# A change to a kernel

A Trainium2 kernel in raw Bass. Each change is traced through the code before it is run; then its result is given, and at the end why.

## The inputs

From the reference program:

~~~python
D_MODEL = 1024
BATCH = 1
SEQ = 1024
DEPTH = 1
N_META = 16
BLOCK = 128
META_PAD = BLOCK - N_META
CONV_CH = 256
CONV_K = 31
POOL_CH = 256
POOL_WINDOWS = (2, 4, 8, 16)
POOL_GROUPS = 4
POOL_GC = POOL_CH // POOL_GROUPS
POOL_OUT = D_MODEL // POOL_GROUPS
ATT_HEADS = 4
HEAD_DIM = 128
ATT_W = ATT_HEADS * HEAD_DIM
N_BRANCH = 3
D_IN = 2 * CONV_CH + POOL_CH + 3 * ATT_W + N_BRANCH * D_MODEL
D_FF = 3 * D_MODEL
FFN_K = 3
EPS = 1e-6
kernel_name = "hybrid_conv_pool_stickbreak_gated"
_drawn_inputs = setup_inputs
def setup_inputs(seed: int = 0) -> dict:
    key = jax.random.key(seed)
    ks = jax.random.split(key, 24)
    L = DEPTH
    return {
        "x": jax.random.normal(ks[0], (BATCH, SEQ, D_MODEL), jnp.float32),
        "meta": jax.random.normal(ks[1], (N_META, D_MODEL), jnp.float32),
        "norm1": 1.0 + 0.02 * jax.random.normal(ks[2], (L, D_MODEL), jnp.float32),
        "w_in": _w(ks[3], (L, D_MODEL, D_IN), D_MODEL),
        "conv_dw_w": _w(ks[4], (L, CONV_K, CONV_CH), CONV_K),
        "conv_dw_b": 0.02 * jax.random.normal(ks[5], (L, CONV_CH), jnp.float32),
        "conv_ln_g": 1.0 + 0.02 * jax.random.normal(ks[6], (L, CONV_CH), jnp.float32),
        "conv_ln_b": 0.02 * jax.random.normal(ks[7], (L, CONV_CH), jnp.float32),
        "w_conv_out": _w(ks[8], (L, CONV_CH, D_MODEL), CONV_CH),
        "b_conv_out": 0.02 * jax.random.normal(ks[9], (L, D_MODEL), jnp.float32),
        "w_pool_grp": _w(ks[10], (L, POOL_GROUPS, POOL_GC, POOL_OUT), POOL_GC),
        "pool_scale": 1.0 + 0.02 * jax.random.normal(ks[11], (L, D_MODEL), jnp.float32),
        "w_attn_out": _w(ks[12], (L, ATT_W, D_MODEL), ATT_W),
        "w_o": _w(ks[13], (L, D_MODEL, D_MODEL), D_MODEL),
        "norm2": 1.0 + 0.02 * jax.random.normal(ks[14], (L, D_MODEL), jnp.float32),
        "w_up": _w(ks[15], (L, D_MODEL, 2 * D_FF), D_MODEL),
        "ffn_dw_w": _w(ks[16], (L, FFN_K, 2 * D_FF), FFN_K),
        "ffn_dw_b": 0.02 * jax.random.normal(ks[17], (L, 2 * D_FF), jnp.float32),
        "w_down": _w(ks[18], (L, D_FF, D_MODEL), D_FF),
        "final_norm": 1.0 + 0.02 * jax.random.normal(ks[19], (D_MODEL,), jnp.float32),
    }
def setup_inputs(seed=0):
    import zlib
    import numpy as np
    out = dict(_drawn_inputs(seed))
    spreads = {}
    factors = {'norm1': 3.889,
     'conv_dw_b': 23.767,
     'conv_ln_g': 60.136,
     'conv_ln_b': 64.0,
     'b_conv_out': 46.184,
     'pool_scale': 6.392,
     'norm2': 13.122,
     'ffn_dw_b': 12.816,
     'final_norm': 8.053}
    for name, (base, spread) in spreads.items():
        noise = np.random.default_rng([zlib.crc32(name.encode()), seed]).standard_normal(out[name].shape)
        drawn = base * np.exp(spread * noise) if base else spread * noise
        out[name] = __import__('jax').numpy.asarray(drawn.astype(out[name].dtype))
    for name, factor in factors.items():
        out[name] = (out[name] * factor).astype(out[name].dtype)
    return out
~~~

## The kernel

This version passes the check below. Parts that the changes do not touch are left out, as marked.

~~~python
import concourse.bass as bass
from concourse import mybir
from contextlib import ExitStack
def hybrid_trunk_kernel(nc, x, meta, norm1, w_in, conv_dw_w, conv_dw_b, conv_ln_g, conv_ln_b, w_conv_out,
                        b_conv_out, w_pool_grp, pool_scale, w_attn_out, w_o, norm2, w_up, ffn_dw_w,
                        ffn_dw_b, w_down, final_norm, out):
    f32, f32r = mybir.dt.float32, mybir.dt.float32r
    ALU, ACT = mybir.AluOpType, mybir.ActivationFunctionType
    COPY = ACT.Copy
    P = 128
    SEQ, DM = x.shape[1], x.shape[2]
    NMETA = meta.shape[0]
    T = NMETA + SEQ
    KC = DM // P
    NT = -(-T // P)
    TP = NT * P
    REST = T - (NT - 1) * P
    TAPS, CONV = conv_dw_w.shape[1], conv_dw_w.shape[2]
    CC = CONV // P
    GRPS, GC, GOUT = w_pool_grp.shape[1:]
    POOLC = GRPS * GC
# ... lines 22 to 24 left out
    HEADS = ATTW // DH
    FF = w_down.shape[1]
    FC = FF // P
    FTAPS = ffn_dw_w.shape[1]
# ... lines 29 to 33 left out
    GROUPS = [(i, 3) for i in range(0, NT, 3)]
    THIRD = [(i * P, min(ni * P, T - i * P)) for i, ni in GROUPS]
    NU = len(THIRD)
    TW = THIRD[0][1]
    QW = T // 4
    TILES = [(i, n) for i in range(T // QW) for n in reversed(range((QW * (i + 1) - 2) // P + 1))]
# ... lines 40 to 46 left out
    VGROUPS = [(i, 3) for i in reversed(range(0, NT, 3))]
    C_N1, C_N2, C_BC, C_PS = 0, KC, 2 * KC, 3 * KC
    C_CB = 4 * KC
    C_LG, C_LB = C_CB + CC, C_CB + 2 * CC
    C_CW = C_CB + 3 * CC
    C_FW = C_CW + TAPS * CC
    C_FB = C_FW + FTAPS * 2 * FC
    NCOL = C_FB + 2 * FC
    SLOT_Q0 = 2 * CC
    SLOT_ATT = SLOT_Q0 + 3
    SLOT_MIX = SLOT_ATT + 3 * (HEADS - 1) + POOLC // P
    SLOT_OUT = SLOT_MIX + 4 * KC
    SLOT_FFN = SLOT_OUT + KC
    HALF_SLOTS = 6 + KC // 2
    SLOT_END = SLOT_FFN + 2 * FC + FC // 3 * (KC // 2)
    UNIT_Q0 = NU * SLOT_Q0
    UNIT_ATT = UNIT_Q0 + 3 * NU
    UNIT_MIX = UNIT_ATT + NU * HEADS + NU * (SLOT_MIX - SLOT_ATT)
    UNIT_OUT = UNIT_MIX + 2 * NU * 3 * KC
    UNIT_FFN = UNIT_OUT + NU * KC
    HALF_UP, HALF_DOWN = 6 * NU, NU * KC
    HALF_UNITS = HALF_UP + HALF_DOWN
    DVE_MIX = UNIT_MIX
# ... lines 70 to 75 stand in the diff
        return UNIT_ATT + (4 * NU) * h
    def slot_left(n):
        if n < SLOT_Q0:
            return 2 * NU * (n // 2 + 1) - 1 + n % 2
        if n < SLOT_ATT:
            return UNIT_Q0 + NU * (n - SLOT_Q0 + 1)
        if n < SLOT_MIX:
            h = min((n - SLOT_ATT) // 3, HEADS - 1)
            return unit_att(h) + NU + NU * (n - slot_att(h, 0) + 1)
        if n < SLOT_OUT:
# ... lines 86 to 94 stand in the diff
        return KC * fillers(h) * min(idx, FILL_STEPS) // FILL_STEPS
    def fill_ended(h, idx):
        return range(fill_bound(h, idx - 1) // KC, fill_bound(h, idx) // KC) if idx >= 1 else range(0)
# ... lines 98 to 106 left out
    B = 4
    ctx = ExitStack()
    with ctx:
        base = [-(-nc.sbuf_base // 32) * 32]
        def place(name, shape, dtype, at):
            return nc.alloc_sbuf_tensor_at(name, shape, dtype, offset=at)
        def take(name, shape, dtype=f32):
# ... lines 114 to 116 left out
            at = base[0]
            base[0] += -(-n // 32) * 32
            return place(name, shape, dtype, at)
        ident = take("ident", [P, P])
        ones = take("ones", [P, P])
        neg_tri = take("neg_tri", [P, P], f32r)
        neg_rest = take("neg_rest", [P, P], f32r)
        cols = take("cols", [P, NCOL])
        eps = take("eps", [P, 1])
# ... lines 126 to 130 left out
        HN = base[0]
        hn_hi = take("hn_hi", [P, KC, T], f32r)
        hn_lo = take("hn_lo", [P, KC, T], f32r)
        ATT = base[0]
        att_hi = take("att_hi", [P, HEADS, T], f32r)
        att_lo = take("att_lo", [P, HEADS, T], f32r)
        R = base[0]
        U, UP = T * B, TP * B
# ... lines 139 to 177 left out
        R_MIX = R + 11 * U + KC * P * B
        mixed = place("mixed", [P, KC, T], f32, R_MIX)
        win = [place(f"win{s}", [P, LEFT + T], f32, R_MIX + s * (LEFT + T) * B) for s in range(2)]
        sq_cv = place("sq_cv", [P, CC, TW], f32, R_MIX + 2 * (LEFT + T) * B)
        std_cv = place("std_cv", [P, T], f32, R_MIX + 2 * (LEFT + T) * B + CC * TW * B)
        assert R_MIX + 2 * (LEFT + T) * B + CC * TW * B + U <= R_CV
        mix_hi = place("mix_hi", [P, KC, T], f32r, HN)
        mix_lo = place("mix_lo", [P, KC, T], f32r, HN + KC * U)
        x_again = place("x_again", [P, NT - 1, DM], f32, ATT)
        h2 = place("h2", [P, KC, T], f32, R)
        x_last = place("x_last", [P, DM], f32, R + 8 * U)
        sq_h = place("sq_h", [P, T], f32, R + 9 * U)
# ... lines 190 to 196 stand in the diff
        final_g = place("final_g", [P, DM], f32, ATT + 2 * UW * B + 4 * U)
        assert 2 * UW * B + 4 * U + DM * B <= 8 * U
        RING = 6
        g_hi = place("g_hi", [P, RING, T], f32r, R + 8 * U)
        g_lo = place("g_lo", [P, RING, T], f32r, R + 14 * U)
        sq_out = [place(f"sq_out{s}", [P, DM], f32, HN + s * DM * B) for s in range(2)]
        y_out = [place(f"y_out{s}", [P, DM], f32, HN + (2 + s) * DM * B) for s in range(3)]
        psum = ctx.enter_context(nc.psum_tensor("psum", [P, 8, 512], f32))
        PZ, PU, PO = [3, 4], [5, 6], 7
        def sem(name):
            return ctx.enter_context(nc.semaphore(name))
# ... lines 208 to 234 left out
        w_lo_done = sem("w_lo_done")
        unit_done = sem("unit_done")
        act_freed = sem("act_freed")
# ... lines 238 to 268 left out
        win_chain = sem("win_chain")
        pooled_ready = sem("pooled_ready")
        mix_chain = sem("mix_chain")
# ... lines 272 to 278 stand in the diff
        ssum_done = sem("ssum_done")
        ss2_done = sem("ss2_done")
# ... lines 281 to 286 stand in the diff
        tap_chain = sem("tap_chain")
        conv_done = sem("conv_done")
        gelu_done = sem("gelu_done")
# ... lines 290 to 394 left out
        def _(e):
            def split_lo(n):
                s = n % 2
                e.wait_ge(w_hi_done, n + 1)
                e.tensor_tensor(wl[s][:, :, :], raw[s][:, :, :], wh[s][:, :, :].bitcast(f32), ALU.subtract)\
                    .then_inc(w_lo_done, 1)
            def split_lo_at(s, n, tiles=KC):
                e.wait_ge(w_hi_done, n + 1)
                e.tensor_tensor(wl[s][:, 0:tiles, :], raw[s][:, 0:tiles, :], wh[s][:, 0:tiles, :].bitcast(f32),
                                ALU.subtract).then_inc(w_lo_done, 1)
# ... lines 405 to 448 left out
            for h in range(HEADS):
# ... lines 450 to 452 left out
                for idx in range(NS):
# ... lines 454 to 459 left out
                    e.tensor_tensor(a_lo[t % 2][:, :], att_w[t % 2][:, :], a_hi[t % 2][:, :].bitcast(f32),
                                    ALU.subtract).then_inc(a_split, 1)
                    lo_pieces(t)
            for t in range(STEPS, STEPS + 5):
# ... lines 464 to 477 stand in the diff
                for i in range(2 * chunks - 2):
                    split_lo_at(i % 2, n + i)
                for m in range(KC // 2):
                    split_lo_at(m % 2, n + (2 * chunks - 2 + m), 6)
                for i in range(2 - tail):
                    split_lo_at(i % 2, n + (2 * chunks - 2 + KC // 2 + i))
            with e.Fori(0, FC // 6 - 1) as it:
                for half in range(2):
                    split_half(it * (2 * HALF_SLOTS) + (SLOT_FFN + 4 + half * HALF_SLOTS), 3)
# ... lines 487 to 490 left out
        def _(e):
            raw_count = [0, 0]
            def split_hi(n, tiles=KC, dmas=1):
                s = n % 2
                raw_count[s] += 16 * dmas
                e.wait_ge(raw_in[s], raw_count[s])
                if n >= 2:
                    e.wait_ge(unit_done, slot_left(n - 2))
                e.activation(wh[s][:, 0:tiles, :], raw[s][:, 0:tiles, :], COPY).then_inc(w_hi_done, 1)
            def split_hi_at(s, left, raw_value, tiles=KC):
                e.wait_ge(raw_in[s], raw_value)
                e.wait_ge(unit_done, left)
                e.activation(wh[s][:, 0:tiles, :], raw[s][:, 0:tiles, :], COPY).then_inc(w_hi_done, 1)
# ... lines 504 to 517 left out
            def hn_hi_group(g):
                c0, cn = THIRD[g]
                for k in range(KC):
# ... lines 521 to 524 left out
                    e.activation(hn_hi[:, k, c0:c0 + cn], psum[:, 3 + n % 4, 0:cn], COPY,
                                 scale=cols[:, C_N1 + k:C_N1 + k + 1]).then_inc(hn_hi_done, 1)
            def token_stats(g):
                i0, ni = GROUPS[g]
# ... lines 529 to 646 left out
            def splits_mix(c, which):
                left = c * (6 * NU) + (UNIT_MIX + (NU * (which + 1) if which < 3 else 6 * NU))
                if which == 0:
                    split_hi_at(0, left, c * 32 + (RAW_MIX[0] + 16))
                if which == 1:
                    e.wait_ge(raw_in[1], c * 48 + (RAW_MIX[1] + 32))
                    e.wait_ge(unit_done, left)
                    e.activation(wh[1][:, 0:HEADS + CC, :], raw[1][:, 0:HEADS + CC, :], COPY)
                    e.activation(raw[1][:, HEADS + CC, :], pool_w[:, bass.ds(c, 1), :].rearrange("p a n -> p (a n)"),
                                 COPY)
                    e.activation(wh[1][:, HEADS + CC, :], pool_w[:, bass.ds(c, 1), :].rearrange("p a n -> p (a n)"),
                                 COPY).then_inc(w_hi_done, 1)
                if which == 2:
                    split_hi_at(0, left, c * 32 + (RAW_MIX[0] + 32))
                if which == 3:
                    split_hi_at(1, left, c * 48 + (RAW_MIX[1] + 48))
# ... lines 663 to 675 left out
            for tt, (t0, tw) in enumerate(THIRD):
                e.wait_ge(var_done, tt + 1)
                e.activation(std_cv[:, t0:t0 + tw], psum[:, (PU[1], PO, PZ[0])[tt], 0:tw], ACT.Sqrt,
                             scale=1.0 / CONV, bias=eps[:, :]).then_inc(stdc_done, 1)
# ... lines 680 to 686 left out
            splits_mix(0, 2)
            e.wait_ge(yc_done, CC)
            for cc in range(CC):
                e.activation(cv[:, cc, :], cv[:, cc, :], ACT.Silu, scale=cols[:, C_LG + cc:C_LG + cc + 1],
                             bias=cols[:, C_LB + cc:C_LB + cc + 1]).then_inc(silu_done, 1)
            for cc in range(CC):
# ... lines 693 to 751 stand in the diff
                if not isinstance(ch, int) or tile_n >= 2:
                    e.wait_ge(conv_done, tile_n - 1)
                if (not isinstance(ch, int) or ch >= 2) and which == 0:
# ... lines 755 to 767 stand in the diff
                e.activation(g[:, :], g[:, :], ACT.Gelu_apprx_tanh).then_inc(gelu_done, 1)
                e.wait_ge(prod_done, ch + 1)
                e.activation(g_hi[:, e6 % RING, :], acc[2 * (e6 % 2) + 1][:, :], COPY).then_inc(g_hi_done, 1)
            def half_body(it6, half, chunks, total_it, last=False):
                u0 = total_it * (2 * HALF_UNITS) + (UNIT_FFN + 2 * NU + half * HALF_UNITS)
                r0 = [total_it * (16 * HALF_SLOTS) + (RAW_FFN[s] + 16 + half * 8 * HALF_SLOTS) for s in range(2)]
                count = 2 * chunks + KC // 2
                for i in range(chunks):
                    e6 = 3 * half + 1 + i
                    for which in range(2):
                        up_tile(it6 + e6, e6, which, u0 + NU * (2 * i + which))
                        s = 2 * i + which
                        split_hi_at(which, u0 + NU * (s + 1), r0[which] + 16 * (s // 2 + 1),
                                    KC if s + 2 < 2 * chunks else 6)
                    gelu_and_hi(it6 + e6, e6)
                for m in range(KC // 2):
                    s = 2 * chunks + m
                    if last and m >= KC // 2 - 2:
# ... lines 786 to 794 stand in the diff
                    half_body(it * 6, half, 3, it)
            it = FC // 6 - 1
            half_body(it * 6, 0, 3, it)
            half_body(it * 6, 1, 2, it, last=True)
            def std_out(i):
                e.wait_ge(mso_done, i + 1)
                e.activation(stat[:, NT + i:NT + i + 1], stat[:, NT + i:NT + i + 1], ACT.Sqrt).then_inc(stdo_done, 1)
            for i in range(SEQ // P):
# ... lines 803 to 805 left out
                e.activation(sq_out[i % 2][:, :].rearrange("p (a n) -> p a n", a=2), psum[:, 2 * (i % 4):2 * (i % 4) + 2, :],
                             ACT.Square, accum_out=stat[:, i:i + 1]).then_inc(sso_done, 1)
# ... lines 808 to 811 left out
        def _(e):
# ... lines 813 to 817 left out
            def norm_group(g):
                i0, ni = GROUPS[g]
# ... lines 820 to 829 left out
            def hn_lo_group(g):
                c0, cn = THIRD[g]
# ... lines 832 to 849 left out
            def conv_tap(i):
# ... lines 851 to 853 left out
                src = glu[:, c, tap + half * T // 2:tap + (half + 1) * T // 2]
# ... lines 855 to 980 left out
            for c in range(CC):
# ... lines 982 to 984 left out
                while w_ < lo_w:
                    dst = win[flip]
# ... lines 987 to 989 left out
                dst = win[flip]
# ... lines 991 to 1003 left out
            for tt, (t0, tw) in enumerate(THIRD):
                e.wait_ge(stdc_done, tt + 1)
                e.reciprocal(std_cv[:, t0:t0 + tw], std_cv[:, t0:t0 + tw]).then_inc(rstdc_done, 1)
            e.wait_ge(rstdc_done, NU)
            for cc in range(CC):
                e.tensor_tensor(cv[:, cc, :], cv[:, cc, :], std_cv[:, :], ALU.mult).then_inc(yc_done, 1)
            for cc in range(CC):
# ... lines 1011 to 1020 stand in the diff
                        e.wait_ge(act_freed, c * (3 * NU) + 3 * NU)
                    e.wait_ge(unit_done, u + 1)
                    e.tensor_tensor(g2, psum[:, 0, 0:tw], g2, ALU.mult).then_inc(dve_freed, 1)
                    e.wait_ge(unit_done, u + 2)
                    e.scalar_tensor_tensor(out=g1, in0=psum[:, 1, 0:tw], scalar=ps, in1=g1,
                                           op0=ALU.mult, op1=ALU.mult).then_inc(dve_freed, 1)
                    e.wait_ge(dve_freed, c * (3 * NU) + (DVE_MIX + 3 * tt + 2))
                    e.tensor_tensor(g1, g1, g2, ALU.add).then_inc(mix_chain, 1)
                    e.wait_ge(unit_done, u + 3)
                    e.scalar_tensor_tensor(out=g0, in0=psum[:, 2, 0:tw], scalar=bc, in1=g0,
                                           op0=ALU.add, op1=ALU.mult).then_inc(dve_freed, 1)
                    e.wait_ge(dve_freed, c * (3 * NU) + (DVE_MIX + 3 * tt + 3))
# ... lines 1033 to 1085 stand in the diff
            def conv3(ch, e6, which):
                j = ch + which * FC
                tile_n = 2 * ch + which
                a_ = acc[2 * (e6 % 2) + which]
                e.wait_ge(act_freed, tile_n * NU + (ACT_FFN + NU))
                w1 = cols[:, bass.ds(j + (C_FW + 2 * FC), 1)]
                w0 = cols[:, bass.ds(j + C_FW, 1)]
                e.scalar_tensor_tensor(out=a_[:, :], in0=up[which][:, 1:1 + T], scalar=w1, in1=a_[:, :],
                                       op0=ALU.mult, op1=ALU.add).then_inc(tap_chain, 1)
                e.wait_ge(tap_chain, tile_n + 1)
                e.scalar_tensor_tensor(out=a_[:, :], in0=up[which][:, 0:T], scalar=w0, in1=a_[:, :],
                                       op0=ALU.mult, op1=ALU.add).then_inc(conv_done, 1)
            def product(ch, e6):
                g, v = acc[2 * (e6 % 2)], acc[2 * (e6 % 2) + 1]
                e.wait_ge(gelu_done, ch + 1)
                e.wait_ge(conv_done, 2 * ch + 2)
                e.tensor_tensor(v[:, :], g[:, :], v[:, :], ALU.mult).then_inc(prod_done, 1)
            def product_lo(ch, e6):
                v = acc[2 * (e6 % 2) + 1]
                e.wait_ge(g_hi_done, ch + 1)
                e.tensor_tensor(g_lo[:, e6 % RING, :], v[:, :], g_hi[:, e6 % RING, :].bitcast(f32), ALU.subtract)\
                    .then_inc(g_done, 1)
            def down(u, m):
                for tt, (t0, tw) in enumerate(THIRD):
                    e.wait_ge(unit_done, u + (NU * m + tt + 1))
                    e.tensor_tensor(h2[:, m, t0:t0 + tw], h2[:, m, t0:t0 + tw], psum[:, NU * (m % 2) + tt, 0:tw],
                                    ALU.add).then_inc(dve_freed, 1)
            def half_body(it, half, chunks):
                u = it * (2 * HALF_UNITS) + (UNIT_FFN + 2 * NU + half * HALF_UNITS + 2 * NU * chunks)
                for i in range(chunks):
                    e6 = 3 * half + 1 + i
                    ch = it * 6 + e6
                    conv3(ch, e6, 0)
                    conv3(ch, e6, 1)
# ... lines 1120 to 1122 left out
                    product(ch, e6)
                    if spread:
                        down(u, 1)
                    product_lo(ch, e6)
                for m in range(2 if chunks == 3 else 0, KC):
                    down(u, m)
            conv3(0, 0, 0)
            conv3(0, 0, 1)
            product(0, 0)
            product_lo(0, 0)
            with e.Fori(0, FC // 6 - 1) as it:
                half_body(it, 0, 3)
                half_body(it, 1, 3)
            half_body(FC // 6 - 1, 0, 3)
            half_body(FC // 6 - 1, 1, 2)
            def finish(i):
                e.wait_ge(stdo_done, i + 1)
                e.reciprocal(stat[:, NT + i:NT + i + 1], stat[:, NT + i:NT + i + 1]).then_inc(rstdo_done, 1)
# ... lines 1141 to 1145 left out
                e.scalar_tensor_tensor(out=y_out[i % 3][:, :].rearrange("p (a n) -> p a n", a=2),
                                       in0=psum[:, 2 * (i % 4):2 * (i % 4) + 2, :], scalar=stat[:, NT + i:NT + i + 1],
                                       in1=final_g[:, :].rearrange("p (a n) -> p a n", a=2),
                                       op0=ALU.mult, op1=ALU.mult).then_inc(y_done, 1)
# ... lines 1150 to 1157 left out
        def _(e):
# ... lines 1159 to 1163 left out
            def tiles(s, ks, rhs, tt, bank, j0=0, ks_rhs=None):
                t0, tw = THIRD[tt]
                for k in ks:
                    last = passes(psum[:, bank, 0:tw], (wh[s][:, k, :], wl[s][:, k, :]),
                                  (rhs[0][:, k, t0:t0 + tw], rhs[1][:, k, t0:t0 + tw]),
                                  start=k == 0, stop=k == KC - 1)
                return last
            hn = (hn_hi, hn_lo)
            e.wait_ge(params_in, 16 * 11)
            e.wait_ge(ident_set, 5)
            at = 0
# ... lines 1175 to 1178 left out
            def xn_transposes(g):
                i0, ni = GROUPS[g]
# ... lines 1181 to 1348 left out
            for pc in range(CC):
                with e.Fori(max(1, pc * KC // CC), (pc + 1) * KC // CC) as c:
                    for br in range(3):
# ... lines 1352 to 1400 stand in the diff
                    if s < 2:
                        e.wait_ge(dve_freed, downs + (NU * (s - 2) + tt + 1))
                    else:
                        e.wait_ge(act_freed, ups + (NU * (s - 2) + tt + 1))
                    last = tiles(s % 2, range(KC), hn, tt, NU * (s % 2) + tt)
                    last.then_inc(unit_done, 1)
            def half_body(it, half, chunks):
                n0 = it * (2 * HALF_SLOTS) + (SLOT_FFN + 2 + half * HALF_SLOTS)
# ... lines 1409 to 1413 left out
                for m in range(KC):
                    s = (m // 2) % 2
                    if m % 2 == 0:
                        e.wait_ge(w_lo_done, n0 + (2 * chunks + m // 2 + 1))
                    for tt, (t0, tw) in enumerate(THIRD):
                        if m < 2:
                            e.wait_ge(act_freed, ups + (NU * (2 * chunks - 2 + m) + tt + 1))
                        else:
                            e.wait_ge(dve_freed, dns + (NU * (m - 2) + tt + 1))
                        for k in range(3):
                            r = (3 * half + k) % RING
                            last = passes(psum[:, NU * (m % 2) + tt, 0:tw],
# ... lines 1426 to 1441 stand in the diff
            half_body(FC // 6 - 1, 0, 3)
            half_body(FC // 6 - 1, 1, 2)
            e.wait_ge(dve_freed, DVE_FFN + HALF_DOWN * (FC // 3))
# ... lines 1445 to 1470 left out
~~~

## The check

Each version is built for the chip and then run in the instruction-level simulator with its race detector on. The run must end, and the outputs must be finite and agree with the reference within bounds. A version can fail by a data race, a semaphore race, a deadlock, NaN or inf, wrong values, a read of memory that it has not written, or a refusal by the build. The simulator fills memory that was never written with NaN and refuses most reads of bytes that still belong to an earlier tile. The race detector takes semaphore waits and drains, with what follows from them, as order. Queue order serves between TensorE's matmuls and transposes, except in the row-tile case below; on another engine it does not order a compute instruction's write after an earlier compute instruction's read, whatever the distance. It also counts as data races, when nothing orders them, two engines on one PSUM bank and 32-partition quadrant, reads included; two matmuls from different row tiles of one tiling mode into one bank and quadrant; and two Pool instructions in which different Q7 cores both read or both write the same 16 partitions, the cores being counted from each operand's start partition. A wait on an engine's compute instruction covers its earlier compute instructions. Most reads of SBUF or PSUM bytes last written under another tensor's name are refused, padding included.

## Change 1, to the kernel above

~~~diff
--- before.py
+++ after.py
@@ -70,6 +70,11 @@
     DVE_FFN = DVE_MIX + 3 * NU * KC
     ACT_OUT = 3 * NU * KC
     ACT_FFN = ACT_OUT + NU * KC
+    OUT_ORDER = [(m, tt) for tt in range(NU) for m in (0, 1)] + \
+                [(m, tt) for m in range(2, KC - 2) for tt in range(NU)] + \
+                [(m, tt) for tt in range(NU) for m in (KC - 2, KC - 1)]
+    TAIL = NU * (KC - 2)
+    EARLY = KC // 2
     def slot_att(h, j):
         return SLOT_ATT + 3 * h + j
     def unit_att(h):
@@ -86,9 +91,9 @@
             c, j = divmod(n - SLOT_MIX, 4)
             return UNIT_MIX + 6 * NU * c + (NU * (j + 1) if j < 3 else 6 * NU)
         if n < SLOT_FFN:
-            return UNIT_OUT + (2 * NU - 1 + n - SLOT_OUT if n < SLOT_OUT + 2 else NU * (n - SLOT_OUT + 1))
+            return UNIT_OUT + OUT_ORDER.index((n - SLOT_OUT, NU - 1)) + 1
         assert n < SLOT_FFN + 2
-        return UNIT_FFN + NU * (n - SLOT_FFN + 1)
+        return UNIT_FFN + 2 * NU - 1 + n - SLOT_FFN
     def fillers(h):
         return 3 * NU if h < HEADS - 1 else NU * (POOLC // P)
     def fill_bound(h, idx):
@@ -190,7 +195,8 @@
         sq_sum = place("sq_sum", [P, T], f32, R + 10 * U)
         R_T4 = R_MIX
         rstd2 = place("rstd2", [P, T], f32, R_T4)
-        scaled = [place(f"scaled{s}", [P, 512], f32, R_T4 + U + s * 2048) for s in range(2)]
+        scaled = [place(f"scaled{s}", [P, TW], f32, R_T4 + U + s * TW * B) for s in range(5)]
+        sq_last = place("sq_last", [P, T], f32, R_T4 + U + 5 * TW * B)
         UW = -(-(FTAPS - 1 + T) // 8) * 8
         up = [place(f"up{s}", [P, UW], f32, ATT + s * UW * B) for s in range(2)]
         acc = [place(f"acc{s}", [P, T], f32, ATT + 2 * UW * B + s * U) for s in range(4)]
@@ -272,7 +278,7 @@
         mix_done = sem("mix_done")
         mix_hi_done = sem("mix_hi_done")
         mix_split = sem("mix_split")
-        h2_copied = sem("h2_copied")
+        mix_lo_early = sem("mix_lo_early")
         xt2_done = sem("xt2_done")
         res_done = sem("res_done")
         sqh_done = sem("sqh_done")
@@ -281,6 +287,7 @@
         std2_done = sem("std2_done")
         rstd2_done = sem("rstd2_done")
         scaled_done = sem("scaled_done")
+        scaled_pool = sem("scaled_pool")
         hn2_hi_done = sem("hn2_hi_done")
         hn2_done = sem("hn2_done")
         up_evac = sem("up_evac")
@@ -464,14 +471,32 @@
                 lo_pieces(t)
             e.wait_ge(o_evac, HEADS * (T // QW))
             e.memset(pool_w[:, :, :], 0.0).then_inc(pool_w_zeroed, 1)
-            with e.Fori(0, KC) as c:
+            def splits_of_chunk(c):
                 n = SLOT_MIX + c * 4
                 split_lo_at(0, n + 2)
                 split_lo_at(1, n + 3, HEADS + CC + 1)
                 split_lo_at(0, n + 4)
-                split_lo_at(1, n + 5)
-            for m in range(KC):
+            with e.Fori(0, KC - 1) as c:
+                splits_of_chunk(c)
+                split_lo_at(1, SLOT_MIX + c * 4 + 5)
+            splits_of_chunk(KC - 1)
+            for tt, (t0, tw) in enumerate(THIRD):
+                e.wait_ge(mix_hi_done, 2 * tt + 1)
+                e.tensor_tensor(mix_lo[:, 0:EARLY, t0:t0 + tw], mixed[:, 0:EARLY, t0:t0 + tw],
+                                mix_hi[:, 0:EARLY, t0:t0 + tw].bitcast(f32), ALU.subtract).then_inc(mix_lo_early, 1)
+                if tt == 0:
+                    split_lo(SLOT_OUT + 1)
+            for m in range(KC - 1):
                 split_lo(SLOT_OUT + 2 + m)
+            for q, (c0, cn) in enumerate(THIRD):
+                for k in range(2, KC):
+                    p_ = (KC - 2) * q + k - 2
+                    e.wait_ge(rstd2_done, q + 1)
+                    if p_ >= 3:
+                        e.wait_ge(hn2_done, (p_ - 3) // (KC - 2) * KC + 2 + (p_ - 3) % (KC - 2) + 1)
+                    e.tensor_tensor(scaled[2 + p_ % 3][:, 0:cn], h2[:, k, c0:c0 + cn], rstd2[:, c0:c0 + cn], ALU.mult)\
+                        .then_inc(scaled_pool, 1)
+            split_lo(SLOT_OUT + KC + 1)
             split_lo(SLOT_FFN + 2)
             split_lo(SLOT_FFN + 3)
             def split_half(n, chunks, tail=0):
@@ -693,59 +718,105 @@
                 e.wait_ge(silu_done, cc + 1)
                 e.activation(s_hi[:, cc, :], cv[:, cc, :], COPY).then_inc(s_hi_done, 1)
             splits_mix(0, 3)
-            with e.Fori(1, KC) as c:
+            def mix_gates(c):
                 load_branch_tiles(c)
                 e.wait_ge(mix_done, c * NU)
                 for j in range(3 * NU):
                     gate_evac(c, j)
                     if j % NU == NU - 1:
                         splits_mix(c, j // NU)
+            with e.Fori(1, KC - 1) as c:
+                mix_gates(c)
                 splits_mix(c, 3)
-            e.wait_ge(unit_done, UNIT_OUT)
+            mix_gates(KC - 1)
+            e.wait_ge(unit_done, UNIT_OUT - 3 * NU)
             for tt, (t0, tw) in enumerate(THIRD):
+                for k0, k1 in ((0, EARLY), (EARLY, KC - 1)):
+                    e.activation(mix_hi[:, k0:k1, t0:t0 + tw], mixed[:, k0:k1, t0:t0 + tw], COPY)\
+                        .then_inc(mix_hi_done, 1)
+            def mix_hi_last(tt):
+                t0, tw = THIRD[tt]
                 e.wait_ge(mix_done, NU * (KC - 1) + tt + 1)
-                for k in range(0, KC, KC // 2):
-                    e.activation(mix_hi[:, k:k + KC // 2, t0:t0 + tw], mixed[:, k:k + KC // 2, t0:t0 + tw], COPY)\
-                        .then_inc(mix_hi_done, 1)
+                e.activation(mix_hi[:, KC - 1, t0:t0 + tw], mixed[:, KC - 1, t0:t0 + tw], COPY)\
+                    .then_inc(mix_hi_done, 1)
+            mix_hi_last(0)
+            mix_hi_last(1)
+            splits_mix(KC - 1, 3)
+            mix_hi_last(2)
             raw_count[0] = RAW_MIX[0] + 32 * KC
             raw_count[1] = RAW_MIX[1] + 48 * KC
-            order = [(m, tt) for tt in range(NU) for m in range(2)]
-            def h2_copy(i, m, tt):
-                t0, tw = THIRD[tt]
+            def h2_copy(i):
+                m, (t0, tw) = OUT_ORDER[i][0], THIRD[OUT_ORDER[i][1]]
                 e.wait_ge(unit_done, UNIT_OUT + i + 1)
-                if i == 0:
-                    e.wait_ge(mix_split, 2 * NU)
                 e.activation(h2[:, m, t0:t0 + tw], psum[:, unit_bank(i), 0:tw], COPY).then_inc(act_freed, 1)
             def square_h(m):
-                spans = [(0, T)] if m < KC - 1 else THIRD
-                for q, (c0, cn) in enumerate(spans):
-                    e.wait_ge(res_done, NU * m + (NU if m < KC - 1 else q + 1))
-                    if m >= 2 and q == 0:
-                        e.wait_ge(ssum_done, m - 1)
-                    dst = sq_sum if m == 0 else sq_h
-                    e.activation(dst[:, c0:c0 + cn], h2[:, m, c0:c0 + cn], ACT.Square).then_inc(sqh_done, 1)
-            for i, (m, tt) in enumerate(order):
-                h2_copy(i, m, tt)
-            split_hi(SLOT_OUT + 2)
+                e.wait_ge(res_done, OUT_ORDER.index((m, NU - 1)) + 1)
+                if m >= 2:
+                    e.wait_ge(ssum_done, m - 1)
+                e.activation((sq_sum if m == 0 else sq_h)[:, :], h2[:, m, :], ACT.Square).then_inc(sqh_done, 1)
+            def square_tail(tt):
+                t0, tw = THIRD[tt]
+                for b_ in range(2):
+                    e.wait_ge(res_done, TAIL + 2 * tt + b_ + 1)
+                    if tt == 0 and b_ == 0:
+                        e.wait_ge(ssum_done, KC - 3)
+                    e.activation((sq_h, sq_last)[b_][:, t0:t0 + tw], h2[:, KC - 2 + b_, t0:t0 + tw], ACT.Square)\
+                        .then_inc(sqh_done, 1)
+            def std2(q):
+                c0, cn = THIRD[q]
+                e.wait_ge(ss2_done, q + 1)
+                e.activation(rstd2[:, c0:c0 + cn], psum[:, PO, 0:cn], ACT.Sqrt, scale=1.0 / DM, bias=eps[:, :])\
+                    .then_inc(std2_done, 1)
+            def hn2_hi(q, ks):
+                c0, cn = THIRD[q]
+                for k in ks:
+                    if k < 2:
+                        e.wait_ge(scaled_done, 2 * q + k + 1)
+                        src = scaled[k]
+                    else:
+                        p_ = (KC - 2) * q + k - 2
+                        e.wait_ge(scaled_pool, p_ + 1)
+                        src = scaled[2 + p_ % 3]
+                    e.activation(hn_hi[:, k, c0:c0 + cn], src[:, 0:cn], COPY,
+                                 scale=cols[:, C_N2 + k:C_N2 + k + 1]).then_inc(hn2_hi_done, 1)
+            for i in range(2 * NU):
+                if i == 2 * NU - 1:
+                    split_hi(SLOT_OUT + 2)
+                h2_copy(i)
             split_hi(SLOT_OUT + 3)
-            for m in range(2, KC):
+            for m in range(2, KC - 2):
                 for tt in range(NU):
-                    h2_copy(NU * m + tt, m, tt)
+                    h2_copy(NU * m + tt)
                 split_hi(SLOT_OUT + m + 2)
                 if m == 2:
                     square_h(0)
                 square_h(m - 1)
-            square_h(KC - 1)
-            for q, (c0, cn) in enumerate(THIRD):
-                e.wait_ge(ss2_done, q + 1)
-                e.activation(rstd2[:, c0:c0 + cn], psum[:, PZ[0] + q, 0:cn], ACT.Sqrt, scale=1.0 / DM,
-                             bias=eps[:, :]).then_inc(std2_done, 1)
-                for k in range(KC):
-                    n = q * KC + k
-                    e.wait_ge(scaled_done, n + 1)
-                    e.activation(hn_hi[:, k, c0:c0 + cn], scaled[n % 2][:, 0:cn], COPY,
-                                 scale=cols[:, C_N2 + k:C_N2 + k + 1]).then_inc(hn2_hi_done, 1)
+            h2_copy(TAIL)
+            h2_copy(TAIL + 1)
+            square_h(KC - 3)
+            e.preload_act_table_set("sqrt_and_others")
+            square_tail(0)
+            h2_copy(TAIL + 2)
+            std2(0)
+            hn2_hi(0, range(0, 4))
+            h2_copy(TAIL + 3)
+            square_tail(1)
+            split_hi(SLOT_OUT + KC)
+            h2_copy(TAIL + 4)
+            hn2_hi(0, range(4, KC))
+            split_hi(SLOT_OUT + KC + 1)
+            h2_copy(TAIL + 5)
+            square_tail(2)
+            for q in (1, 2):
+                std2(q)
+                hn2_hi(q, range(KC))
             RAW_FFN = list(raw_count)
+            def up_third(e6, which, tt, w2, bb):
+                t0, tw = THIRD[tt]
+                bank = psum[:, NU * which + tt, 0:tw]
+                e.activation(up[which][:, FTAPS - 1 + t0:FTAPS - 1 + t0 + tw], bank, COPY)
+                e.activation(acc[2 * (e6 % 2) + which][:, t0:t0 + tw], bank, ACT.Identity, scale=w2, bias=bb)\
+                    .then_inc(act_freed, 1)
             def up_tile(ch, e6, which, u):
                 j = ch + which * FC
                 tile_n = 2 * ch + which
@@ -755,13 +826,9 @@
                     e.wait_ge(g_done, ch - 1)
                 w2 = cols[:, bass.ds(j + (C_FW + (FTAPS - 1) * 2 * FC), 1)]
                 bb = cols[:, bass.ds(j + C_FB, 1)]
-                dst = acc[2 * (e6 % 2) + which]
-                for tt, (t0, tw) in enumerate(THIRD):
+                for tt in range(NU):
                     e.wait_ge(unit_done, u + (tt + 1))
-                    bank = psum[:, NU * which + tt, 0:tw]
-                    e.activation(up[which][:, FTAPS - 1 + t0:FTAPS - 1 + t0 + tw], bank, COPY)
-                    last = e.activation(dst[:, t0:t0 + tw], bank, ACT.Identity, scale=w2, bias=bb)
-                    last.then_inc(act_freed, 1)
+                    up_third(e6, which, tt, w2, bb)
             def gelu_and_hi(ch, e6):
                 g = acc[2 * (e6 % 2)]
                 e.wait_ge(conv_done, 2 * ch + 1)
@@ -786,9 +853,14 @@
                         break
                     tiles = 6 if s + 2 < count else KC
                     split_hi_at(s % 2, u0 + (2 * NU * chunks + 2 * NU * (m + 1)), r0[s % 2] + 16 * (s // 2 + 1), tiles)
-            for which in range(2):
-                up_tile(0, 0, which, UNIT_FFN + NU * which)
-                split_hi_at(which, slot_left(SLOT_FFN + which), RAW_FFN[which] + 16)
+            for u in range(2 * NU):
+                which, j = u % 2, (u % 2) * FC
+                if u == 2 * NU - 1:
+                    split_hi_at(0, slot_left(SLOT_FFN), RAW_FFN[0] + 16)
+                e.wait_ge(unit_done, UNIT_FFN + u + 1)
+                at = j + C_FW + (FTAPS - 1) * 2 * FC
+                up_third(0, which, u // 2, cols[:, at:at + 1], cols[:, C_FB + j:C_FB + j + 1])
+            split_hi_at(1, slot_left(SLOT_FFN + 1), RAW_FFN[1] + 16)
             gelu_and_hi(0, 0)
             with e.Fori(0, FC // 6 - 1) as it:
                 for half in range(2):
@@ -1011,10 +1083,11 @@
                 e.wait_ge(s_hi_done, cc + 1)
                 e.tensor_tensor(s_lo[:, cc, :], cv[:, cc, :], s_hi[:, cc, :].bitcast(f32), ALU.subtract)\
                     .then_inc(s_ready, 1)
-            def mix_chunk(c):
+            def mix_chunk(c, thirds=range(NU)):
                 bc = cols[:, bass.ds(c + C_BC, 1)]
                 ps = cols[:, bass.ds(c + C_PS, 1)]
-                for tt, (t0, tw) in enumerate(THIRD):
+                for tt in thirds:
+                    t0, tw = THIRD[tt]
                     g0, g1, g2 = (gate[:, br, t0:t0 + tw] for br in range(3))
                     u = c * (6 * NU) + (UNIT_MIX + 3 * NU + 3 * tt)
                     if tt == 0:
@@ -1033,53 +1106,79 @@
                     e.wait_ge(mix_chain, c * NU + (tt + 1))
                     e.tensor_tensor(mixed[:, bass.ds(c, 1), t0:t0 + tw].rearrange("p a n -> p (a n)"), g0, g1, ALU.add)\
                         .then_inc(mix_done, 1)
-            with e.Fori(0, KC) as c:
+            with e.Fori(0, KC - 1) as c:
                 mix_chunk(c)
-            for tt, (t0, tw) in enumerate(THIRD):
-                for b_, k in enumerate(range(0, KC, KC // 2)):
-                    e.wait_ge(mix_hi_done, 2 * tt + b_ + 1)
-                    e.tensor_tensor(mix_lo[:, k:k + KC // 2, t0:t0 + tw], mixed[:, k:k + KC // 2, t0:t0 + tw],
-                                    mix_hi[:, k:k + KC // 2, t0:t0 + tw].bitcast(f32), ALU.subtract)\
-                        .then_inc(mix_split, 1)
-            for m in range(KC):
-                for g, (c0, cn) in enumerate(THIRD):
-                    n = NU * m + g
-                    e.wait_ge(xt2_done, n + 1)
-                    e.wait_ge(act_freed, ACT_OUT + (2 * NU if m < 2 else NU * (m + 1)))
-                    e.tensor_tensor(h2[:, m, c0:c0 + cn], h2[:, m, c0:c0 + cn], psum[:, PZ[0] + n % 5, 0:cn], ALU.add)\
-                        .then_inc(res_done, 1)
+            def mix_lo_part(k0, k1, tt, hi_count):
+                t0, tw = THIRD[tt]
+                e.wait_ge(mix_hi_done, hi_count)
+                e.tensor_tensor(mix_lo[:, k0:k1, t0:t0 + tw], mixed[:, k0:k1, t0:t0 + tw],
+                                mix_hi[:, k0:k1, t0:t0 + tw].bitcast(f32), ALU.subtract).then_inc(mix_split, 1)
+            for tt in range(NU):
+                mix_chunk(KC - 1, [tt])
+                mix_lo_part(EARLY, KC - 1, tt, 2 * tt + 2)
+                mix_lo_part(KC - 1, KC, tt, 2 * NU + tt + 1)
+            def residual(i):
+                m, (t0, tw) = OUT_ORDER[i][0], THIRD[OUT_ORDER[i][1]]
+                e.wait_ge(xt2_done, i + 1)
+                e.wait_ge(act_freed, ACT_OUT + i + 1)
+                e.tensor_tensor(h2[:, m, t0:t0 + tw], h2[:, m, t0:t0 + tw], psum[:, PZ[0] + i % 5, 0:tw], ALU.add)\
+                    .then_inc(res_done, 1)
+            def sum_tail(tt):
+                t0, tw = THIRD[tt]
+                for b_ in range(2):
+                    e.wait_ge(sqh_done, KC - 2 + 2 * tt + b_ + 1)
+                    if b_ == 1:
+                        e.wait_ge(ssum_done, KC - 3 + 2 * tt + 1)
+                    elif tt == 0:
+                        e.wait_ge(ssum_done, KC - 3)
+                    e.tensor_tensor(sq_sum[:, t0:t0 + tw], sq_sum[:, t0:t0 + tw], (sq_h, sq_last)[b_][:, t0:t0 + tw],
+                                    ALU.add).then_inc(ssum_done, 1)
+            def rstd2_of(q):
+                c0, cn = THIRD[q]
+                e.wait_ge(std2_done, q + 1)
+                e.reciprocal(rstd2[:, c0:c0 + cn], rstd2[:, c0:c0 + cn]).then_inc(rstd2_done, 1)
+                e.wait_ge(rstd2_done, q + 1)
+                for k in range(2):
+                    if q >= 1:
+                        e.wait_ge(hn2_done, KC * (q - 1) + k + 1)
+                    e.tensor_tensor(scaled[k][:, 0:cn], h2[:, k, c0:c0 + cn], rstd2[:, c0:c0 + cn], ALU.mult)\
+                        .then_inc(scaled_done, 1)
+            def hn2_lo(q, ks):
+                c0, cn = THIRD[q]
+                for k in ks:
+                    src = scaled[k] if k < 2 else scaled[2 + ((KC - 2) * q + k - 2) % 3]
+                    e.wait_ge(hn2_hi_done, KC * q + k + 1)
+                    e.scalar_tensor_tensor(out=hn_lo[:, k, c0:c0 + cn], in0=src[:, 0:cn],
+                                           scalar=cols[:, C_N2 + k:C_N2 + k + 1],
+                                           in1=hn_hi[:, k, c0:c0 + cn].bitcast(f32),
+                                           op0=ALU.mult, op1=ALU.subtract).then_inc(hn2_done, 1)
+            for m in range(KC - 2):
+                for j in range(NU):
+                    residual(NU * m + j)
                 if m >= 2:
                     mm = m - 1
                     e.wait_ge(sqh_done, mm + 1)
                     if mm >= 2:
                         e.wait_ge(ssum_done, mm - 1)
                     e.tensor_tensor(sq_sum[:, :], sq_sum[:, :], sq_h[:, :], ALU.add).then_inc(ssum_done, 1)
-            for q, (c0, cn) in enumerate(THIRD):
-                e.wait_ge(sqh_done, KC - 1 + q + 1)
-                if q == 0:
-                    e.wait_ge(ssum_done, KC - 2)
-                e.tensor_tensor(sq_sum[:, c0:c0 + cn], sq_sum[:, c0:c0 + cn], sq_h[:, c0:c0 + cn], ALU.add)\
-                    .then_inc(ssum_done, 1)
-            for q, (c0, cn) in enumerate(THIRD):
-                e.wait_ge(std2_done, q + 1)
-                e.reciprocal(rstd2[:, c0:c0 + cn], rstd2[:, c0:c0 + cn]).then_inc(rstd2_done, 1)
-                e.wait_ge(rstd2_done, q + 1)
-                def lo_of(n):
-                    k = n % KC
-                    e.wait_ge(hn2_hi_done, n + 1)
-                    e.scalar_tensor_tensor(out=hn_lo[:, k, c0:c0 + cn], in0=scaled[n % 2][:, 0:cn],
-                                           scalar=cols[:, C_N2 + k:C_N2 + k + 1],
-                                           in1=hn_hi[:, k, c0:c0 + cn].bitcast(f32),
-                                           op0=ALU.mult, op1=ALU.subtract).then_inc(hn2_done, 1)
-                for k in range(KC):
-                    n = q * KC + k
-                    if n >= 2:
-                        e.wait_ge(hn2_done, n - 1)
-                    e.tensor_tensor(scaled[n % 2][:, 0:cn], h2[:, k, c0:c0 + cn], rstd2[:, c0:c0 + cn], ALU.mult)\
-                        .then_inc(scaled_done, 1)
-                    if k >= 1:
-                        lo_of(n - 1)
-                lo_of(q * KC + KC - 1)
+            residual(TAIL)
+            residual(TAIL + 1)
+            e.wait_ge(sqh_done, KC - 2)
+            e.wait_ge(ssum_done, KC - 4)
+            e.tensor_tensor(sq_sum[:, :], sq_sum[:, :], sq_h[:, :], ALU.add).then_inc(ssum_done, 1)
+            sum_tail(0)
+            residual(TAIL + 2)
+            rstd2_of(0)
+            hn2_lo(0, range(0, 4))
+            residual(TAIL + 3)
+            sum_tail(1)
+            hn2_lo(0, range(4, KC))
+            residual(TAIL + 4)
+            residual(TAIL + 5)
+            sum_tail(2)
+            for q in (1, 2):
+                rstd2_of(q)
+                hn2_lo(q, range(KC))
             for s in range(2):
                 e.memset(up[s][:, 0:FTAPS - 1], 0.0).then_inc(up_pads_set, 1)
             e.wait_ge(up_pads_set, 2)
@@ -1352,49 +1451,46 @@
                         for tt in range(NU):
                             gate_unit(c, br, tt)
                     branch_units(c, pc)
-            def out_unit(i, m, tt):
-                n = SLOT_OUT + m
-                if i < 2 * NU:
-                    for b_ in range(2):
-                        e.wait_ge(mix_split, 2 * tt + b_ + 1)
+            def out_unit(i):
+                m, tt = OUT_ORDER[i]
+                if i < 2 * NU and m == 0:
+                    e.wait_ge(mix_lo_early, tt + 1)
+                    e.wait_ge(mix_split, 2 * tt + 2)
                 if i < NU:
                     e.wait_ge(dve_freed, DVE_FFN - NU + i + 1)
                 else:
                     e.wait_ge(act_freed, ACT_OUT + i - NU + 1)
-                e.wait_ge(w_lo_done, n + 1)
+                e.wait_ge(w_lo_done, SLOT_OUT + m + 1)
                 last = tiles(m % 2, range(KC), (mix_hi, mix_lo), tt, unit_bank(i))
                 last.then_inc(unit_done, 1)
-            def x_transposes(m):
-                for g, (i0, ni) in enumerate(GROUPS):
-                    n = NU * m + g
-                    if n >= 5:
-                        e.wait_ge(res_done, n - 4)
-                    for i in range(i0, i0 + ni):
-                        if i < NT - 1:
-                            last = e.transpose(psum[:, PZ[0] + n % 5, (i - i0) * P:(i - i0 + 1) * P],
-                                               x_again[:, i, m * P:(m + 1) * P], ident[:, :])
-                        else:
-                            last = e.transpose(psum[:, PZ[0] + n % 5, (i - i0) * P:(i - i0) * P + REST], x_last[0:REST, m * P:(m + 1) * P],
-                                               ident[0:REST, 0:REST])
-                    last.then_inc(xt2_done, 1)
-            i = 0
-            for tt in range(NU):
-                for m in range(2):
-                    out_unit(i, m, tt)
-                    i += 1
+            def x_transposes(i):
+                m, (i0, ni) = OUT_ORDER[i][0], GROUPS[OUT_ORDER[i][1]]
+                if i >= 5:
+                    e.wait_ge(res_done, i - 4)
+                for tile in range(i0, i0 + ni):
+                    r, src = (P, x_again[:, tile, :]) if tile < NT - 1 else (REST, x_last[0:REST, :])
+                    at = (tile - i0) * P
+                    last = e.transpose(psum[:, PZ[0] + i % 5, at:at + r], src[:, m * P:(m + 1) * P], ident[0:r, 0:r])
+                last.then_inc(xt2_done, 1)
+            def sum_of_squares(q):
+                c0, cn = THIRD[q]
+                e.wait_ge(ssum_done, KC - 3 + 2 * q + 2)
+                if q >= 1:
+                    e.wait_ge(std2_done, q)
+                e.matmul(psum[:, PO, 0:cn], ones[:, :], sq_sum[:, c0:c0 + cn], start=True, stop=True)\
+                    .then_inc(ss2_done, 1)
+            for i in range(2 * NU):
+                out_unit(i)
             e.wait_ge(x_again_in, 64)
-            x_transposes(0)
-            x_transposes(1)
-            for m in range(2, KC):
-                for tt in range(NU):
-                    out_unit(i, m, tt)
-                    i += 1
-                x_transposes(m)
-            for q, (c0, cn) in enumerate(THIRD):
-                e.wait_ge(ssum_done, KC - 2 + q + 1)
-                e.wait_ge(res_done, NU * KC)
-                e.matmul(psum[:, PZ[0] + q, 0:cn], ones[:, :], sq_sum[:, c0:c0 + cn], start=True, stop=True)\
-                    .then_inc(ss2_done, 1)
+            for i in range(2 * NU):
+                x_transposes(i)
+            for i in range(2 * NU, NU * KC):
+                out_unit(i)
+                x_transposes(i)
+                if i == TAIL + 2:
+                    sum_of_squares(0)
+                if i == TAIL + 4:
+                    sum_of_squares(1)
             def up_tile(n, s, ups, downs):
                 e.wait_ge(w_lo_done, n + s + 1)
                 for tt in range(NU):
@@ -1426,16 +1522,17 @@
                                           (wh[s][:, 2 * k + m % 2, :], wl[s][:, 2 * k + m % 2, :]),
                                           (g_hi[:, r, t0:t0 + tw], g_lo[:, r, t0:t0 + tw]), k == 0, k == 2)
                         last.then_inc(unit_done, 1)
-            for which in range(2):
-                n = SLOT_FFN + which
-                e.wait_ge(w_lo_done, n + 1)
-                for tt in range(NU):
-                    if which == 0:
-                        e.wait_ge(hn2_done, KC * (tt + 1))
-                    if which == 0:
-                        e.wait_ge(act_freed, ACT_FFN + NU * (which - 1) + tt + 1)
-                    last = tiles(which, range(KC), hn, tt, NU * which + tt)
-                    last.then_inc(unit_done, 1)
+            for u in range(2 * NU):
+                which, tt = u % 2, u // 2
+                if tt == 0:
+                    e.wait_ge(w_lo_done, SLOT_FFN + which + 1)
+                if which == 0:
+                    e.wait_ge(hn2_done, KC * (tt + 1))
+                    e.wait_ge(act_freed, ACT_FFN - NU + tt + 1)
+                last = tiles(which, range(KC), hn, tt, NU * which + tt)
+                last.then_inc(unit_done, 1)
+                if u == 0:
+                    sum_of_squares(2)
             with e.Fori(0, FC // 6 - 1) as it:
                 half_body(it, 0, 3)
                 half_body(it, 1, 3)
~~~

### Trace

1. The diff, hunk by hunk.
 - Constants: `OUT_ORDER` (24 units), `TAIL`, `EARLY`; `slot_left` for the out and first FFN slots.
 - SBUF: five `scaled` buffers and `sq_last` on top of `mixed`.
 - Semaphores: `mix_lo_early` and `scaled_pool` added, `h2_copied` removed.
 - First engine's block (the one holding `split_lo`): last mix chunk unrolled, early `mix_lo`, `split_lo` calls reordered, `scaled[2..4]` produced.
 - ACT: last gates peeled off, `mix_hi` split up, tail squares, `std2`, `hn2_hi`, `split_hi` moved, `preload_act_table_set`, first FFN tiles interleaved.
 - DVE: `mix_lo_part`, `residual`, `sum_tail`, `rstd2_of`, `hn2_lo`.
 - PE: `out_unit`, `x_transposes` on banks 3..7, `sum_of_squares` on bank 7, first six FFN units interleaved.

2. Sizes. T = 1040, NT = 9, NU = 3, THIRD = (0,384), (384,384), (768,272), KC = 8, TAIL = 18, U = 4160 bytes. `OUT_ORDER` is (0,0),(1,0),(0,1),(1,1),(0,2),(1,2), then m = 2..5 by thirds, then (6,0),(7,0),(6,1),(7,1),(6,2),(7,2) at 18..23. `slot_left` gives +5 and +6 for m = 0 and 1, +23 and +24 for m = 6 and 7. The FFN slots give UNIT_FFN+5 and +6, matching u = 4 and 5. The counts agree.

3. Does the new scratch fit? From R_MIX: `rstd2` 4160, `scaled` 5 × 1536 = 7680, `sq_last` 4160, in all 16000 bytes, inside the 33280 of `mixed`. The end is R + 15U + 3456, so `g_lo` slot 0 (R + 14U) overlaps part of `scaled` and `sq_last`. `product_lo` writes it after `g_hi_done`, which follows ACT's wait on FFN units, which follow PE's `hn2_done` waits up to 24. That chain covers the readers, so the overlap is ordered.

4. Can `mix_hi` overwrite `hn_hi` while gates still read it? ACT waits `unit_done, UNIT_OUT - 3 * NU`. The nine gate units of chunk 7 precede its nine branch units (`u = c * (6 * NU) + (UNIT_MIX + 3 * NU + 3 * tt)`), so hn has been read by then. `mixed` chunks 0..6 are covered by `mix_done` 21 inside `mix_gates(7)`.

5. Does the handover around chunk 7 lock? DVE finishes third 0 of chunk 7; `mix_hi_last(0)` raises `mix_hi_done` to 7, and `mix_lo_part(KC - 1, KC, 0, 7)` proceeds. Third 1 reaches 8. Then `splits_mix(7, 3)` waits for UNIT_OUT, which needs only the remaining branch units, and DVE can free their banks. The first engine's `split_lo(SLOT_OUT + 1)` waits for that split and continues. No cycle here.

6. Do `hn_hi` third q and `mix_hi` third q collide? `std2(0)` waits `ss2_done` 1, and PE issues that matmul after unit 20; all tt = 0 units are at or below 19. For q = 1 the matmul comes after 22, while tt = 1 units end at 21. The Trainium skill's TensorE page says matmuls complete in program order, so these reads are finished.

7. Is bank 7 shared safely? `x_transposes` uses 3 + i%5, so bank 7 at i = 4, 9, 14, 19. `sum_of_squares(0)` waits `ssum_done` 7, incremented after `residual(19)` on DVE. The next two also wait `std2_done` 1 and 2. Unit u = 1 uses bank 3 after `sum_of_squares(2)`, whose `ssum_done` 11 follows residuals 20..23. Closed.

8. Square counts. `square_h(0..5)` gives `sqh_done` 6 and the tails give 7..12. `ssum_done` reaches 4 in the DVE loop, 5 before `sum_tail(0)`, then 7, 9 and 11. Each wait matches its producer.

9. Who produces `scaled[2]`, and behind what? `scaled_pool` is incremented only in the first engine's block, after
 `for m in range(KC - 1): split_lo(SLOT_OUT + 2 + m)`.
 Here m = 0..6, so the slots are SLOT_OUT+2 to SLOT_OUT+8. `split_lo(n)` does `e.wait_ge(w_hi_done, n + 1)`, so m = 6 needs `w_hi_done` at least SLOT_OUT+9.

10. Who supplies that count? One increment belongs to each slot, in slot order: `splits_mix(7, 3)` is SLOT_OUT+1, count SLOT_OUT+2. Then on ACT:
 - at i = 5, `split_hi(SLOT_OUT + 2)`: count SLOT_OUT+3;
 - `split_hi(SLOT_OUT + 3)`: SLOT_OUT+4;
 - loop m = 2..5, `split_hi(SLOT_OUT + m + 2)`: slots +4..+7, count SLOT_OUT+8;
 - `split_hi(SLOT_OUT + KC)`: slot +8, count SLOT_OUT+9.
 The last stands after `h2_copy(TAIL + 2)`, `std2(0)`, `hn2_hi(0, range(0, 4))`, `h2_copy(TAIL + 3)` and `square_tail(1)`.

11. Can ACT reach it? `hn2_hi(0, range(0, 4))` takes k = 0 and 1 from DVE's `scaled_done` 1 and 2. At k = 2, p_ = 0 and the line is `e.wait_ge(scaled_pool, p_ + 1)`, i.e. 1. That increment lies behind the m = 6 `split_lo`, which waits for SLOT_OUT+9, which lies behind this ACT wait. Each queue stops at its own wait.

12. Could another increment break the loop? Counting all six out-phase splits before k = 2 gives SLOT_OUT+8, one short. The baseline ties count to slot (`split_lo` waits n + 1 for every n), so no spare increment exists. The later `split_hi_at` calls also sit behind the same ACT wait. The cycle depends on no timing.

13. What do the others do? DVE issues k = 0 and 1 of `hn2_lo` and waits for `hn2_hi_done` 3. PE runs on to `sum_of_squares(1)` and waits for `ssum_done` 9, since `sum_tail(1)` is behind DVE's wait. Nothing frees ACT.

14. Weighing. Accesses before this point were found ordered. Whether `preload_act_table_set` is accepted by the builder is not shown and is not counted. The ACT / `scaled_pool` / `w_hi_done` cycle is certain on every schedule, so the run is expected to stop before any output is stored.

Verdict before the run: it deadlocks (chance of passing: 3 in 100).

### Result

The version deadlocked.

~~~text
DeadlockException: Deadlock detected!
simulate(): machine quiescent with 16 timeline(s) still parked — deadlock:
  core 0 I-11371: parked on SemWait { wait: SyncWait { sync_type: semaphore, id: 176, ant_name: Some("ssum_done"), wait_mode: sem_ge_imm, wait_value: Some(9), wait_reg: None }, receive_overhead_ns: 12 }
  core 0 I-1140: parked on SemWait { wait: SyncWait { sync_type: semaphore, id: 131, ant_name: Some("w_hi_done"), wait_mode: sem_ge_imm, wait_value: Some(59), wait_reg: None }, receive_overhead_ns: 35 }
  core 0 I-259: parked on SemWait { wait: SyncWait { sync_type: semaphore, id: 173, ant_name: Some("xt2_done"), wait_mode: sem_ge_imm, wait_value: Some(24), wait_reg: None }, receive_overhead_ns: 0 }
  core 0 I-3076: parked on SemWait { wait: SyncWait { sync_type: semaphore, id: 181, ant_name: Some("scaled_pool"), wait_mode: sem_ge_imm, wait_value: Some(1), wait_reg: None }, receive_overhead_ns: 8 }
[cut]
~~~

## Trying a fix

Steps 9 to 11: `w_hi_done` 59 is SLOT_OUT+9, `scaled_pool` 1 the ACT wait; the message is cut. Slot SLOT_OUT+8 must be split after third 0 is scaled. Separately, interleaving leaves `conv3(0, 0, 0)` waiting for ACT_FFN+3, while `up[0]` completes at ACT_FFN+5.

~~~diff
--- before.py
+++ after.py
@@ -487,5 +487,5 @@
                 if tt == 0:
                     split_lo(SLOT_OUT + 1)
-            for m in range(KC - 1):
+            for m in range(KC - 2):
                 split_lo(SLOT_OUT + 2 + m)
             for q, (c0, cn) in enumerate(THIRD):
@@ -497,4 +497,6 @@
                     e.tensor_tensor(scaled[2 + p_ % 3][:, 0:cn], h2[:, k, c0:c0 + cn], rstd2[:, c0:c0 + cn], ALU.mult)\
                         .then_inc(scaled_pool, 1)
+                if q == 0:
+                    split_lo(SLOT_OUT + KC)
             split_lo(SLOT_OUT + KC + 1)
             split_lo(SLOT_FFN + 2)
@@ -1226,4 +1228,5 @@
                 for m in range(2 if chunks == 3 else 0, KC):
                     down(u, m)
+            e.wait_ge(act_freed, ACT_FFN + 2 * NU - 1)
             conv3(0, 0, 0)
             conv3(0, 0, 1)
~~~

Before third 0 the first engine now needs only SLOT_OUT+8, which ACT supplies ahead of `hn2_hi`. Slot SLOT_OUT+8 follows that third, early enough for FFN unit 0 and thus `sum_of_squares(2)`, so no cycle replaces the old one. The added DVE wait covers FFN units 0, 2 and 4, which write all of `up[0]` and its accumulator. The left-out load waits remain the main risk; the printed counts all close. Chance of passing: 85 in 100.

The patched version passed the check.

The run confirms that the patched version ends with right values and no race; it was not run on a chip. The patch cures the deadlock and keeps the whole change. "Slot SLOT_OUT+8 must be split after third 0 is scaled" is too strict: ACT needs only `p_` 0 and 1 before that split's `split_hi`, so a place after k = 3 would do. The `conv3` wait was not tested alone.

## Why change 1 failed

The rule comes from the code: a wait cannot be met by an increment that is queued behind a wait for something which itself is queued behind the first wait. Before the change DVE made every `scaled` tile, and ACT waited for `scaled_done`, so no `scaled` tile was queued behind a `split_lo`. A chip would hang too (not run): the Trainium skill's page on debugging hangs lists unsatisfiable semaphore waits as a cause of kernel hangs.

For `conv3` the rule is that a count covers only the evacuations first in ACT's order. Before, the three of `which` 0 came first.

The trace in hindsight. The verdict was right. Steps 9 to 12 decided it, and the message shows both waits. Step 13's PE wait at `ssum_done` 9 is confirmed too.

One fault went unnamed in the trace. The first FFN units now alternate `which`, so the last third of `up[0]` is the fifth evacuation, while the failing `conv3(0, 0, 0)` waits `act_freed` only for ACT_FFN + 3 and reads `up[which][:, 1:1 + T]`. That unordered read lay beyond the deadlock; no run showed it, and the patched version orders it. Step 12's count of one increment per slot rested partly on left-out lines; the message settles it, since the first engine is parked at 59 while ACT is parked at `scaled_pool` 1.

To carry over. When an engine takes on new products for a consumer that also feeds its older work, list each queue in order and compare the last count it waits for before each product with the count the consumer reaches before needing that product. When units are reordered, recount every wait on their shared semaphore.
